# A change to a kernel

A Trainium2 kernel in raw Bass. Each change is traced through the code before it is run; then its result is given, and at the end why.

## The inputs

From the reference program:

~~~python
D_MODEL = 1024
BATCH = 1
SEQ = 256
DEPTH = 4
N_MIXERS = 3
BLK = 128
D_FF = 2816
PLE_DIM = 256
LN_EPS = 1e-5
ROPE_THETA = 10000.0
DEEPNORM_ALPHA = (2 * DEPTH) ** 0.25
DEEPNORM_BETA = (8 * DEPTH) ** -0.25
SB_HEADS = 16
SB_HEAD_DIM = 64
SWA_Q_HEADS = 16
SWA_KV_HEADS = 2
SWA_HEAD_DIM = 64
SWA_WINDOW = 128
DIL_HEADS = 16
DIL_HEAD_DIM = 64
DIL_GROUPS = ((128, 1), (512, 4), (2048, 16))
N_SB = (DEPTH + 2) // 3
N_SWA = (DEPTH + 1) // 3
N_DIL = DEPTH // 3
NEG_INF = -1e30
kernel_name = 'hybrid_interleaved_sb_swa_dilated_macaron'
_drawn_inputs = setup_inputs
def setup_inputs(seed: int = 0) -> dict:
    key = jax.random.key(seed)
    ks = jax.random.split(key, 18)
    f32 = jnp.float32
    def nrm(k, shape, scale):
        return jax.random.normal(k, shape, f32) * scale
    sb_w = SB_HEADS * SB_HEAD_DIM
    swa_in = (SWA_Q_HEADS + 2 * SWA_KV_HEADS) * SWA_HEAD_DIM
    swa_w = SWA_Q_HEADS * SWA_HEAD_DIM
    dil_in = len(DIL_GROUPS) * 3 * DIL_HEADS * DIL_HEAD_DIM
    dil_w = DIL_HEADS * DIL_HEAD_DIM
    return {
        'x': nrm(ks[0], (BATCH, SEQ, D_MODEL), 1.0),
        'p': nrm(ks[1], (DEPTH, BATCH, SEQ, PLE_DIM), 1.0),
        'ffn1_w_in': nrm(ks[2], (DEPTH, D_MODEL, 2 * D_FF), D_MODEL ** -0.5),
        'ffn1_w_out': nrm(ks[3], (DEPTH, D_FF, D_MODEL), D_FF ** -0.5 * DEEPNORM_BETA),
        'ffn2_w_in': nrm(ks[4], (DEPTH, D_MODEL, 2 * D_FF), D_MODEL ** -0.5),
        'ffn2_w_out': nrm(ks[5], (DEPTH, D_FF, D_MODEL), D_FF ** -0.5 * DEEPNORM_BETA),
        'ln_g': 1.0 + nrm(ks[6], (DEPTH, 3, D_MODEL), 0.02),
        'ln_b': nrm(ks[7], (DEPTH, 3, D_MODEL), 0.02),
        'sb_w_in': nrm(ks[8], (N_SB, D_MODEL, 3 * sb_w), D_MODEL ** -0.5),
        'sb_w_out': nrm(ks[9], (N_SB, sb_w, D_MODEL), sb_w ** -0.5 * DEEPNORM_BETA),
        'swa_w_in': nrm(ks[10], (N_SWA, D_MODEL, swa_in), D_MODEL ** -0.5),
        'swa_sinks': nrm(ks[11], (N_SWA, SWA_Q_HEADS), 0.5),
        'swa_w_out': nrm(ks[12], (N_SWA, swa_w, D_MODEL), swa_w ** -0.5 * DEEPNORM_BETA),
        'dil_w_in': nrm(ks[13], (N_DIL, D_MODEL, dil_in), D_MODEL ** -0.5),
        'dil_w_out': nrm(ks[14], (N_DIL, dil_w, D_MODEL), dil_w ** -0.5 * DEEPNORM_BETA),
        'ple_w_proj': nrm(ks[15], (DEPTH, PLE_DIM, D_MODEL), PLE_DIM ** -0.5),
        'ple_w_gate': nrm(ks[16], (DEPTH, D_MODEL, D_MODEL), D_MODEL ** -0.5),
    }
def setup_inputs(seed=0):
    import zlib
    import numpy as np
    out = dict(_drawn_inputs(seed))
    spreads = {}
    factors = {'swa_sinks': 24.833}
    for name, (base, spread) in spreads.items():
        noise = np.random.default_rng([zlib.crc32(name.encode()), seed]).standard_normal(out[name].shape)
        drawn = base * np.exp(spread * noise) if base else spread * noise
        out[name] = __import__('jax').numpy.asarray(drawn.astype(out[name].dtype))
    for name, factor in factors.items():
        out[name] = (out[name] * factor).astype(out[name].dtype)
    return out
~~~

## The kernel

This version passes the check below. Parts that the changes do not touch are left out, as marked.

~~~python
from contextlib import ExitStack
import concourse.bass as bass
from concourse import mybir
F32 = mybir.dt.float32
F32R = mybir.dt.float32r
I32 = mybir.dt.int32
AX = mybir.AxisListType
ALU = mybir.AluOpType
ACT = mybir.ActivationFunctionType
P = 128
D = 1024
S = 256
NT = S // P
# ... lines 14 to 16 left out
HD = 64
HALF = 8
PAIRS = HALF // 2
# ... lines 20 to 26 left out
BLK = 512
SUB = 256
NJ = (FF - BLK) // SUB
# ... lines 30 to 32 left out
NG = len(DIL)
DW = 3 * P
CLS = 4
CW = S // CLS
CONST = {}
_at = 0
for _name, _n in (("ident", P), ("lower", P), ("ones", P), ("kill", 2 * P), ("swa", 3 * P),
# ... lines 40 to 46 left out
class Signal:
    def __init__(self, sem):
        self.sem, self.place = sem, {}
    def note(self, *key):
        self.place[key] = len(self.place) + 1
    def at(self, *key):
        return self.place[key]
# ... lines 54 to 82 left out
def build_program(nc, A, out):
    ctx = ExitStack()
    with ctx:
        def sb(name, shape, dt=F32):
            return ctx.enter_context(nc.sbuf_tensor(name, shape, dt))
# ... lines 88 to 93 left out
        hth = sb("hth", [P, D // P, NT, P], F32R)
        htl = sb("htl", [P, D // P, NT, P], F32R)
        pth, ptl = hth[:, 0:2], htl[:, 0:2]
# ... lines 97 to 99 left out
        ident_r = sb("ident_r", [P, P], F32R)
        kill_r = sb("kill_r", [P, 2, P], F32R)
        lower_r = sb("lower_r", [P, P], F32R)
        ones_r = sb("ones_r", [P, P], F32R)
# ... lines 104 to 116 left out
        qT = part(NG * 4 * S).rearrange("p (g c s) -> p g c s", g=NG, c=4)
        kT = part(NG * 4 * S).rearrange("p (g c s) -> p g c s", g=NG, c=4)
        vv = part(NG * NT * BLK).rearrange("p (g t n) -> p g t n", g=NG, t=NT)
        qk = part(NT * BLK).rearrange("p (t n) -> p t n", t=NT)
        ra = part(BLK)
        rb = part(BLK)
        scores_ = part(3 * 2 * SW)
        ssc = scores_.rearrange("p (b m n) -> p b m n", b=3, m=2)
        dsc = scores_[:, 0:3 * 2 * DW].rearrange("p (b m n) -> p b m n", b=3, m=2)
        probs_ = part(2 * 2 * DW)
        eT = probs_.rearrange("p (b m n) -> p b m n", b=2, m=2)
        o = part(4 * S).rearrange("p (c t m) -> p c t m", c=4, t=NT)
        sg = arena[:, 0:NT * BLK].rearrange("p (t n) -> p t n", t=NT)
        hb = arena[:, NT * BLK:2 * NT * BLK].rearrange("p (t n) -> p t n", t=NT)
        gs, us, hs = (arena[:, (2 * NT + n) * BLK:(2 * NT + n + 1) * BLK].rearrange("p (c n) -> p c n", c=2) for n in range(3))
        eg = arena[:, 0:NT * D].rearrange("p (t n) -> p t n", t=NT)
        xn = arena[:, 0:NT * D].rearrange("p (t n) -> p t n", t=NT)
        sq = arena[:, NT * D:NT * D + D]
        q1t = qT[:, 2].rearrange("p c s -> p (c s)").rearrange("p (t n) -> p t n", t=NT)
        kvt = kT[:, 1:3].rearrange("p g c s -> p (g c s)")[:, 0:NT * 256].rearrange("p (t n) -> p t n", t=NT)
        def pair_buffer(of):
            v = of[:, 1:3].rearrange("p g c s -> p (g c s)")[:, 0:4 * 384]
            return v.rearrange("p (b h n) -> p b h n", b=2, h=2)
        sw = pair_buffer(qT)
        ssp = pair_buffer(kT)
        sa = pair_buffer(vv)
        sph, spl = (v.rearrange("p c t m -> p (c t m)").rearrange("p (b h n) -> p b h n", b=2, h=2) for v in (hth[:, 0:6], htl[:, 0:6]))
        ps = ctx.enter_context(nc.psum_tensor("ps", [P, 8, BLK], F32))
        def zpair(h):
            b = (4, 6)[h % 2]
            return ps[:, b:b + 2, 0:384]
        def sb_o(h):
            return ps[:, h // 2, h % 2 * S:(h % 2 + 1) * S]
        sb_oall = ps[:, 0:2, :].rearrange("p b (c t m) -> p (b c) t m", c=2, t=NT)
        vst = vv[:, 1:3].rearrange("p g t n -> p (g t) n")
        def by_class(of):
            return of.rearrange("p k t m -> p k (t m)").rearrange("p k (w r) -> p k r w", r=CLS)
        def classes(of):
            return of.rearrange("p k t m -> p k (t m)").rearrange("p k (r w) -> p k r w", r=CLS)
        def dil_o():
            return ps[:, 2:4, :].rearrange("p b (c r w) -> p (b c) r w", c=2, r=CLS)
        def swa_tile(t):
            return slice(t * P, (1 + 2 * t) * P)
        def swa_keys(t, sink):
            return slice(t * (P + 1), t * (P + 1) + (t + 1) * P + sink)
        def swa_z(s):
            return 6 if s == 1 else 4
        def swa_o(hh):
            return ps[:, 2 * hh:2 * hh + 2, :].rearrange("p b (c t m) -> p (b c) t m", c=2, t=NT)
        def y_bank(i, t, c):
            kind, l = stages[i][0:2]
            if kind == "mix" and mixer_of(l) != "dil":
                return (4 if c else {"sb": 2, "swa": 0}[mixer_of(l)]) + t
# ... lines 170 to 176 left out
        ident = const("ident")
        def signal(name):
            return Signal(ctx.enter_context(nc.semaphore(name)))
        def semaphore(name):
            return ctx.enter_context(nc.semaphore(name))
# ... lines 182 to 191 left out
        stored = [semaphore(f"stored{t}") for t in range(NT)]
# ... lines 193 to 199 left out
        x_new = signal("x_new")
# ... lines 201 to 206 left out
        tok_done = signal("tok_done")
# ... lines 208 to 231 left out
        NST = len(stages)
        ends = {}
        scaled = set()
        def note_stream(key, i):
            for t in range(NT):
                for c in range(2):
                    t_ready.note(key, i, t, c), th_done.note(key, i, t, c), tl_done.note(key, i, t, c)
        note_stream("x", 0)
        for kind, l, i, u0, n in stages:
# ... lines 241 to 307 left out
            for t in range(NT):
                x_new.note(i, t, 0), x_new.note(i, t, 1)
                if kind != "ple":
                    mean_done.note(i, t), xn_done.note(i, t), ssq_done.note(i, t), rstd_done.note(i, t)
            if i + 1 < NST:
                note_stream("x", i + 1)
        norm_index = {i: 3 * l + ("ffn1", "mix", "ffn2").index(kind) for kind, l, i, _, _ in stages if kind != "ple"}
        def wait(eng, sig, *key):
            eng.wait_ge(sig.sem, sig.at(*key))
        def view(ring, slot, ncol):
            return ring[:, slot, :].rearrange("p (k n) -> p k n", n=ncol)
        block = ctx.enter_context(nc.Block())
        @block.sync
        def _(sp):
            st = {"u": 0}
            def load(src, rows, cols, ncol):
                u = st["u"]
                st["u"] += 1
                if u >= RAWS:
                    sp.wait_ge(lo_done, u - RAWS + 1)
                nk = UW // ncol
                v = src.rearrange("(k p) n -> p k n", p=P)
                sp.dma_start(view(raw, u % RAWS, ncol), v[:, rows:rows + nk, cols:cols + ncol]).then_inc(landed[u % RAWS], 16)
            def ffn(l, i, win, wout):
                for col in (0, FF):
                    for k in range(0, 8, 2):
                        load(win, k, col, BLK)
                        if i == 0 and col == 0 and k == 2:
                            load_x(1)
                if i == 0:
                    sp.dma_start(consts[:, P:CONST["sink"][0]], A["consts"][:, P:]).then_inc(c_landed, 16)
                    sp.dma_start(const("sink"), A["swa_sinks"][0].partition_broadcast(P)).then_inc(p_landed, 16)
                norm_load(i)
                def down(*chunks):
                    for c in range(2):
                        for k in chunks:
                            load(wout, k, c * BLK, BLK)
                for j in range(1, NJ + 1):
                    for col in (0, FF):
                        for k in (0, 4):
                            load(win, k, BLK + (j - 1) * SUB + col, SUB)
                    if j == 1:
                        down(0), down(2)
                    elif j < NJ - 1:
                        down(2 * j)
                down(2 * NJ - 2)
                down(2 * NJ, 2 * NJ + 2)
            def load_x(t):
                sp.dma_start(x[:, t, :], A["x"][0].rearrange("(t p) n -> p t n", p=P)[:, t, :]).then_inc(x_landed[t], 16)
            def norm_load(i):
                n = norm_index[i]
                if n:
                    before = i - 1 if i - 1 in norm_index else i - 2
                    wait(sp, x_new, before, 1, 1)
                sp.dma_start(gb[:, 0, :], A["ln_g"].rearrange("l k n -> (l k) n")[n].partition_broadcast(P)).then_inc(g_landed, 16)
                sp.dma_start(gb[:, 1, :], A["ln_b"].rearrange("l k n -> (l k) n")[n].partition_broadcast(P)).then_inc(b_landed, 16)
            sp.dma_start(ident, A["consts"][:, 0:P]).then_inc(i_landed, 16)
            load_x(0)
            for kind, l, i, u0, n in stages:
# ... lines 367 to 371 left out
                elif kind == "mix":
                    name = mixer_of(l)
                    win, wout = A[f"{name}_w_in"][l // 3], A[f"{name}_w_out"][l // 3]
                    for what, hh, g in steps_of(l):
# ... lines 376 to 378 left out
                        elif what != "attn":
                            col = g * 3 * D + "qkv".index(what) * D + hh * BLK
                            if name == "sb" and what != "v":
                                for part in range(2):
                                    for k in (0, 4):
                                        load(win, k, col + part * SUB, SUB)
                            else:
                                for k in range(0, 8, 2):
                                    load(win, k, col, BLK)
                    norm_load(i)
                    y = [(k, c) for k in range(0, 8, 2) for c in range(2)]
                    if name != "dil":
                        y[0:4] = sorted(y[0:4], key=lambda kc: kc[1])
                    for k, c in y[0:4] + sorted(y[4:8], key=lambda kc: kc[1]):
                        load(wout, k, c * BLK, BLK)
                else:
                    if l:
                        wait(sp, t_ready, "p", i - 4)
                    sp.dma_start(pin[:], A["p"][l, 0].rearrange("(t p) n -> p t n", p=P)).then_inc(p_landed, 16)
                    for k in range(0, 8, 2):
                        for c in range(2):
                            load(A["ple_w_gate"][l], k, c * BLK, BLK)
                    for c in range(2):
                        load(A["ple_w_proj"][l], 0, c * BLK, BLK)
            for t in range(NT):
                wait(sp, x_new, NST - 1, t, 1)
                sp.dma_start(out[0].rearrange("(t p) n -> p t n", p=P)[:, t, :], x[:, t, :]).then_inc(stored[t], 16)
            for t in range(NT):
                sp.wait_ge(stored[t], 16)
        @block.gpsimd
        def _(pool):
            pool.memset(mhalf[:], -0.5).then_inc(mh_done, 1)
            pool.wait_ge(mh_done, 1)
            for kind, l, i, u0, n in stages:
                if kind != "ple":
                    for t in range(NT):
                        wait(pool, ssq_done, i, t)
                        pool.tensor_scalar(veps[:, t, :], ssq[:, t, :], 1.0 / D, EPS, ALU.mult, ALU.add).then_inc(mh_done, 1)
                        pool.wait_ge(mh_done, 2 + 2 * norm_index[i] + t)
                        pool.tensor_tensor(rstd[:, t, :], veps[:, t, :], mhalf[:], ALU.pow).then_inc(rstd_done.sem, 1)
        @block.scalar
        def _(act):
            st = {"u": 0, "own": 0}
            def own(ins):
                st["own"] += 1
                ins.then_inc(own_act, 1)
                act.wait_ge(own_act, st["own"])
            def split(n=1):
                for _ in range(n):
                    u = st["u"]
                    if u >= UNITS:
                        return
                    st["u"] += 1
                    act.wait_ge(landed[u % RAWS], 16 * (u // RAWS + 1))
                    if u >= RING:
                        act.wait_ge(w_used, u - RING + 1)
                    act.activation(wh[:, u % RING, :], raw[:, u % RAWS, :], ACT.Copy,
                                   scale=HD ** -0.5 if u in scaled else 1.0).then_inc(hi_done, 1)
            def stream_t(key, i, t):
                for c in range(2):
                    wait(act, t_ready, key, i, t, c)
                    act.activation(xh[:, 4 * c:4 * c + 4, t, :], ps[:, x_bank(i, t, c), :].rearrange("p (k m) -> p k m", m=P),
                                   ACT.Copy).then_inc(th_done.sem, 1)
            def hidden_t(i):
                act.wait_ge(t_ready.sem, t_ready.at("h", i))
                for t in range(NT):
                    ins = act.activation(hth[:, 0:4, t, :], ps[:, 4 + t, :].rearrange("p (c m) -> p c m", m=P), ACT.Copy)
                ins.then_inc(th_done.sem, 1)
            def hidden_hi(i, j):
                act.wait_ge(h_done.sem, h_done.at(i, j))
                act.activation(hth[:, h_slot(j):h_slot(j) + 2].rearrange("p c t m -> p c (t m)"), hs, ACT.Copy).then_inc(th_done.sem, 1)
            def silu(i, j):
                if j:
                    act.wait_ge(gs_done.sem, gs_done.at(i, j))
                    ins = act.activation(gs, gs, ACT.Silu)
                else:
                    act.wait_ge(w_used, ends["gate", i, 0])
                    for t in range(NT):
                        ins = act.activation(sg[:, t], ps[:, t, :], ACT.Silu)
                ins.then_inc(silu_done.sem, 1)
            def to(u0, n):
                split(u0 + n - st["u"])
# ... lines 461 to 472 left out
            def boundary(kind, i):
                if kind == "ple":
                    split(1)
                    act.wait_ge(w_used, ends["gate", i])
                    sigmoid(i, 1)
                    split(1)
                for t in range(NT):
                    if kind != "ple":
                        wait(act, mean_done, i, t)
                        act.activation(sq, x[:, t, :], ACT.Square, bias=nmean[:, t, :], accum_out=ssq[:, t, :]).then_inc(ssq_done.sem, 1)
                    if i + 1 < NST:
                        stream_t("x", i + 1, t)
            def copy_t(kind, i, what, hh, g):
                wait(act, t_ready, what, i, hh, g)
# ... lines 487 to 497 left out
            def dil(i, u0):
# ... lines 499 to 518 left out
                for hh in range(2):
                    b = 36 * hh
                    late = None
                    for g in range(NG):
                        for what in "qk":
# ... lines 524 to 529 left out
                            if late == ("q", 0, 2):
                                wait(act, tl_done, "x", i, 1, 1)
                                act.activation(classes(hth), by_class(xh), ACT.Copy).then_inc(xph_done.sem, 1)
# ... lines 533 to 589 left out
            def half0_out(i):
                act.wait_ge(w_used, ends["y", i] - 8)
                wait(act, o_done, i)
                act.activation(xh[:, 0:4], o, ACT.Copy).then_inc(th_done.sem, 1)
            def sb(i, u0):
                def logs(hh, h):
# ... lines 596 to 599 left out
                    own(act.activation(w, zpair(h), ACT.Abs))
                    own(act.activation(w, w, ACT.Exp, scale=-1.0))
                    act.activation(w, w, ACT.Ln, bias=1.0).then_inc(ln_done.sem, 1)
                def weights(hh, h):
                    act.wait_ge(cum_done.sem, cum_done.at(i, hh, h))
                    act.activation(sa[:, h % 2], zpair(h), ACT.Exp).then_inc(a_done.sem, 1)
# ... lines 606 to 616 left out
                    logs(hh, 3)
                    if hh == 1:
                        to(u0, 31)
                    weights(hh, 2)
                    if hh == 1:
                        to(u0, 32)
                    weights(hh, 3)
                    act.wait_ge(acc_ready.sem, acc_ready.at("o", i, hh))
                    if hh == 0:
                        act.activation(o, sb_oall, ACT.Copy).then_inc(o_done.sem, 1)
                    else:
                        act.activation(xh[:, 4:8], sb_oall, ACT.Copy).then_inc(th_done.sem, 1)
            def ple(i):
                split(2)
                wait(act, t_ready, "p", i)
                act.activation(pth[:], ps[:, 0, :].rearrange("p (c t m) -> p c t m", c=2, t=NT), ACT.Copy).then_inc(th_done.sem, 1)
                split(4)
                wait(act, acc_ready, "gate", i)
                sigmoid(i, 0)
            def sigmoid(i, t):
                act.activation(eg[:, t, :], ps[:, 4 + 2 * t:6 + 2 * t, :].rearrange("p c n -> p (c n)"),
                               ACT.Sigmoid).then_inc(sig_done.sem, 1)
            split(1)
            stream_t("x", 0, 0)
            split(3)
            stream_t("x", 0, 1)
            for kind, l, i, u0, n in stages:
                assert st["u"] == u0 + LEAD, (kind, st["u"], u0)
                if i == 1:
                    act.wait_ge(c_landed, 16)
                    act.wait_ge(p_landed, 16)
                    act.activation(ident_r[:], ident, ACT.Copy).then_inc(masks_done, 1)
                    act.activation(lower_r[:], const("lower"), ACT.Copy).then_inc(masks_done, 1)
                    act.activation(ones_r[:], const("ones"), ACT.Copy).then_inc(masks_done, 1)
                    act.activation(kill_r[:], const("kill").rearrange("p (b q) -> p b q", b=2), ACT.Copy).then_inc(masks_done, 1)
                if kind in ("ffn1", "ffn2"):
                    act.preload_act_table(ACT.Silu)
                    ffn(i, u0)
                elif kind == "mix":
                    if mixer_of(l) == "sb":
                        act.preload_act_table_set("natural_log_exp_and_others")
                    else:
                        act.preload_act_table(ACT.Exp)
                    {"sb": sb, "swa": swa, "dil": dil}[mixer_of(l)](i, u0)
                else:
                    act.preload_act_table(ACT.Sigmoid)
# ... lines 663 to 665 left out
                elif kind == "ple":
                    split(2)
                boundary(kind, i)
        @block.vector
        def _(dve):
            st = {"u": 0, "own": 0}
            def own(ins):
                st["own"] += 1
                ins.then_inc(own_dve, 1)
                dve.wait_ge(own_dve, st["own"])
            def split(n=1):
                for _ in range(n):
                    u = st["u"]
                    if u >= UNITS:
                        return
                    st["u"] += 1
                    dve.wait_ge(hi_done, u + 1)
                    if u in scaled:
                        ins = dve.scalar_tensor_tensor(wl[:, u % RING, :], raw[:, u % RAWS, :], HD ** -0.5, wh[:, u % RING, :].bitcast(F32),
                                                       ALU.mult, ALU.subtract)
                    else:
                        ins = dve.tensor_tensor(wl[:, u % RING, :], raw[:, u % RAWS, :], wh[:, u % RING, :].bitcast(F32), ALU.subtract)
                    ins.then_inc(lo_done, 1)
            def stream_t(key, i, t):
                for c in range(2):
                    wait(dve, th_done, key, i, t, c)
                    dve.tensor_tensor(xl[:, 4 * c:4 * c + 4, t, :], ps[:, x_bank(i, t, c), :].rearrange("p (k m) -> p k m", m=P),
                                      xh[:, 4 * c:4 * c + 4, t, :].bitcast(F32), ALU.subtract).then_inc(tl_done.sem, 1)
            def hidden_t(i):
                dve.wait_ge(th_done.sem, th_done.at("h", i, 0))
                for t in range(NT):
                    ins = dve.tensor_tensor(htl[:, 0:4, t, :], ps[:, 4 + t, :].rearrange("p (c m) -> p c m", m=P),
                                            hth[:, 0:4, t, :].bitcast(F32), ALU.subtract)
                ins.then_inc(tl_done.sem, 1)
            def hidden_lo(i, j):
                dve.wait_ge(th_done.sem, th_done.at("h", i, j))
                at = slice(h_slot(j), h_slot(j) + 2)
                dve.tensor_tensor(htl[:, at].rearrange("p c t m -> p c (t m)"), hs, hth[:, at].rearrange("p c t m -> p c (t m)").bitcast(F32),
                                  ALU.subtract).then_inc(tl_done.sem, 1)
            def gate_sum(i, j):
                dve.wait_ge(w_used, ends["gate", i, j])
                dve.tensor_reduce(gs, ps[:, 0:2, :].rearrange("p c (r n) -> p c n r", r=2), AX.X, ALU.add).then_inc(gs_done.sem, 1)
            def hidden(i, j):
                dve.wait_ge(w_used, ends["up", i, j])
                if j:
                    own(dve.tensor_reduce(us, ps[:, 2:4, :].rearrange("p c (r n) -> p c n r", r=2), AX.X, ALU.add))
                    dve.wait_ge(silu_done.sem, silu_done.at(i, j))
# ... lines 713 to 718 left out
            def to(u0, n):
                split(u0 + n - st["u"])
# ... lines 721 to 734 left out
            def y_wait(kind, i, t, c):
                if t == 0:
                    wait(dve, acc_ready, "y", i, c)
                else:
                    dve.wait_ge(w_used, ends["y", i] - (0 if c else 1 if kind == "ple" else 2))
            def residual(kind, i, t, c):
                y_wait(kind, i, t, c)
                h = slice(c * BLK, (c + 1) * BLK)
                return dve.scalar_tensor_tensor(x[:, t, h], x[:, t, h], ALPHA, ps[:, y_bank(i, t, c), :], ALU.mult, ALU.add,
                                                accum_out=rsum[:, t, c:c + 1])
            def center(i, t, ins):
                own(ins)
                dve.tensor_scalar(nmean[:, t, :], rsum[:, t, 0:1], rsum[:, t, 1:2], -1.0 / D, ALU.add, ALU.mult).then_inc(mean_done.sem, 1)
                wait(dve, mean_done, i, t)
# ... lines 749 to 753 left out
            def scale(i, t):
                wait(dve, xn_done, i, t)
                wait(dve, rstd_done, i, t)
                for c in range(2):
                    h = slice(c * BLK, (c + 1) * BLK)
                    dve.scalar_tensor_tensor(x[:, t, h], xn[:, t, h], rstd[:, t, :], gb[:, 1, h], ALU.mult,
                                             ALU.add).then_inc(x_new.sem, 1)
            def embed(i, t):
                for c in range(2):
                    if c == 0:
                        wait(dve, sig_done, i, t)
                    y_wait("ple", i, t, c)
                    h = slice(c * BLK, (c + 1) * BLK)
                    own(dve.tensor_tensor(eg[:, t, h], eg[:, t, h], ps[:, 2 * t + c, :], ALU.mult))
                    dve.tensor_tensor(x[:, t, h], x[:, t, h], eg[:, t, h], ALU.add).then_inc(x_new.sem, 1)
            def boundary(kind, i):
                more = i + 1 < NST
                if kind == "ple":
                    for t in range(NT):
                        embed(i, t)
                        if t == 0:
                            split(2)
                        if more:
                            stream_t("x", i + 1, t)
# ... lines 778 to 782 left out
                stream_t("x", i + 1, 0)
                center(i, 1, residual(kind, i, 1, 1))
                scale(i, 1)
                stream_t("x", i + 1, 1)
# ... lines 787 to 798 left out
            def tokens(kind, what, i, hh, g):
# ... lines 800 to 810 left out
                if what == "v" and g == 0:
                    ins = dve.tensor_copy(vv[:, 0, :, :], ps[:, pair:pair + 2, :])
# ... lines 813 to 816 left out
                if what == "kv":
                    ins = dve.tensor_copy(vv[:, 0, :, 0:P], ps[:, pair:pair + 2, P:2 * P])
                    ins.then_inc(v_done.sem, 1)
            def dil(i, u0):
# ... lines 821 to 836 left out
                for hh in range(2):
                    b = 36 * hh
                    for g in range(NG):
                        for what in "qk":
# ... lines 841 to 843 left out
                            if (what, hh, g) == ("q", 0, 2):
                                dve.tensor_copy(classes(htl), by_class(xl)).then_inc(xpl_done.sem, 1)
# ... lines 846 to 925 left out
            def half0_out(i):
                wait(dve, th_done, "o", i, 0)
                dve.tensor_tensor(xl[:, 0:4], o, xh[:, 0:4].bitcast(F32), ALU.subtract).then_inc(tl_done.sem, 1)
            def sb(i, u0):
                def soft(hh, h):
                    dve.wait_ge(ln_done.sem, ln_done.at(i, hh, h))
                    own(dve.scalar_tensor_tensor(ssp[:, h % 2], zpair(h), 0.0, sw[:, h % 2], ALU.max, ALU.add))
                    own(dve.tensor_copy(sph[:, h % 2], ssp[:, h % 2]))
                    dve.tensor_tensor(spl[:, h % 2], ssp[:, h % 2], sph[:, h % 2].bitcast(F32), ALU.subtract).then_inc(sp_done.sem, 1)
# ... lines 935 to 957 left out
                    soft(hh, 0)
                    soft(hh, 1)
                    if hh == 0:
                        summed("q", 1, 0)
                    if hh == 1:
                        tokens("sb", "v", i, 1, 0)
                        half0_out(i)
                    to(u0, b + 18 + 2 * (hh == 0))
                    soft(hh, 2)
                    soft(hh, 3)
                    if hh == 0:
                        summed("q", 1, 1)
                    else:
                        to(u0, 32)
                dve.wait_ge(th_done.sem, th_done.at("o", i, 1))
                dve.tensor_tensor(xl[:, 4:8], sb_oall, xh[:, 4:8].bitcast(F32), ALU.subtract).then_inc(tl_done.sem, 1)
            def ple(i):
                split(2)
                wait(dve, th_done, "p", i)
                dve.tensor_tensor(ptl[:], ps[:, 0, :].rearrange("p (c t m) -> p c t m", c=2, t=NT), pth[:].bitcast(F32),
                                  ALU.subtract).then_inc(tl_done.sem, 1)
                split(4)
            split(1)
            stream_t("x", 0, 0)
            split(3)
            stream_t("x", 0, 1)
            for kind, l, i, u0, n in stages:
                assert st["u"] == u0 + LEAD, (kind, st["u"], u0)
                if i == 1:
                    dve.wait_ge(c_landed, 16)
                    dve.wait_ge(p_landed, 16)
                    own(dve.tensor_scalar(nsink[:], const("sink"), -1.0, None, ALU.mult))
                if kind in ("ffn1", "ffn2"):
                    ffn(i, u0)
                elif kind == "mix":
                    {"sb": sb, "swa": swa, "dil": dil}[mixer_of(l)](i, u0)
                    to(u0, n + LEAD)
                else:
                    ple(i)
                    split(2)
                boundary(kind, i)
        @block.tensor
        def _(pe):
            st = {"u": 0}
            def three(out_, a_h, a_l, u, k, ncol, start, stop, cols=None):
                b_h = view(wh, u % RING, ncol)[:, k, :]
                b_l = view(wl, u % RING, ncol)[:, k, :]
                pe.matmul(out_, a_h, b_h, start=start, stop=False)
                pe.matmul(out_, a_h, b_l, start=False, stop=False)
                return pe.matmul(out_, a_l, b_h, start=False, stop=stop)
# ... lines 1008 to 1038 left out
            def transposes(src, n, bank, t, at=0):
                for c in range(n):
                    ins = pe.transpose(ps[:, bank + c // 4, (c % 4) * P:(c % 4 + 1) * P], src[:, at + c * P:at + (c + 1) * P], ident)
                return ins
            def stream_t(key, i, t):
                for c in range(2):
                    if i:
                        wait(pe, x_new, i - 1, t, c)
                    else:
                        pe.wait_ge(x_landed[t], 16)
                    transposes(x[:, t, :], 4, x_bank(i, t, c), t, c * BLK).then_inc(t_ready.sem, 1)
            def y_items(nunits, ah, al, banks=lambda t, c: 4 + 2 * t + c, n0=0, chunk0=0, first=True, last=True):
                items = []
                for n in range(nunits):
                    k, c = n // 2, n % 2
                    items.append(lambda t, k=k, c=c: (banks(t, c), chunk0 + 2 * k, BLK, ah, al, first and k == 0,
# ... lines 1055 to 1065 left out
            def opening(i, half1):
                def f(t, n):
                    if n == 0:
                        wait(pe, tl_done, "x", i, t, 0)
                    if n == half1:
                        wait(pe, tl_done, "x", i, t, 1)
                    if (t, n) == (0, 3):
                        stream_t("x", i, 1)
                return f
            def closing(i, more=None):
                def f(t, n):
                    if more:
                        more(t, n)
                    if (t, n) == (1, 3) and i + 1 < NST:
                        stream_t("x", i + 1, 0)
                return f
            def by_column(half, bank):
# ... lines 1083 to 1085 left out
                for c in range(2):
                    for k in range(4):
                        n = 4 * half + k
# ... lines 1089 to 1097 left out
            def ffn(i):
                run(col_items(0, BLK), True, before=opening(i, 2))
                run(col_items(2, BLK), False)
                def down(j):
                    pe.wait_ge(tl_done.sem, tl_done.at("h", i, j))
                    if j == 0:
                        run(y_items(4, hth, htl, last=False), False)
                    else:
                        run(y_items(2, hth, htl, chunk0=h_slot(j), first=False, last=False), False)
# ... lines 1107 to 1122 left out
                y0 = y_items(2, hth, htl, chunk0=h_slot(NJ - 1), first=False, last=False)
                y1 = y_items(2, hth, htl, chunk0=h_slot(NJ), first=False)
                run([y0[0], y1[0], y0[1], y1[1]], True, y=(1, 3),
                    before=closing(i, lambda t, n: wait(pe, tl_done, "h", i, NJ) if (t, n) == (0, 1) else None))
            def head_t(kind, i, what, hh, g):
                wait(pe, tok_done, what, i, hh, g)
# ... lines 1129 to 1133 left out
            def swa(i):
                def z(s):
                    if s > 1:
                        pe.wait_ge(s_done.sem, s_done.at(i, s - (1 if s > 2 else 2)))
                    for t in range(NT):
                        for m in range(2):
                            pb = slice(HD * m, HD * (m + 1))
# ... lines 1141 to 1143 left out
                def tr(s):
# ... lines 1145 to 1149 left out
                    for m in range(2):
                        for b in range(3):
                            at = b * P + (b > 0)
                            ins = pe.transpose(ps[:, 6 + m, b * P:(b + 1) * P], ssc[:, s % 3, m, at:at + P], ident)
                    ins.then_inc(t_ready.sem, 1)
                def av(s):
                    pe.wait_ge(eT_done.sem, eT_done.at(i, s))
                    hh = s // PAIRS
                    d = slice(hh * HD, (hh + 1) * HD)
                    for kb in range(2):
                        for m in range(2):
                            out_ = swa_o(hh)[HD * m:HD * (m + 1), s % PAIRS, kb:NT, :]
                            ins = pe.matmul(out_.rearrange("p t m -> p (t m)"), vv[:, 0, kb, d], eT[:, s % 2, m, 2 * kb * P:(2 + kb) * P],
# ... lines 1163 to 1165 left out
                q1 = col_items(bank_of("swa", "q", 1), BLK)
                y = y_items(8, xh, xl, banks=lambda t, c: y_bank(i, t, c))
                q0 = col_items(bank_of("swa", "q", 0), BLK)
# ... lines 1169 to 1202 left out
            def dil(i):
                def z(hh, s):
# ... lines 1205 to 1208 left out
                    for g in range(NG):
                        for r in range(2):
                            own = slice((2 * t + r) * CW, (2 * t + r + 1) * CW)
                            keys = own if g else slice(0, S)
                            at = S + CW * ((g - 1) ^ r) if g else 0
                            for m in range(2):
                                pb = slice(HD * m, HD * (m + 1))
# ... lines 1216 to 1225 left out
                def av(hh, s):
                    pe.wait_ge(eT_done.sem, eT_done.at(i, hh, s))
                    c, t = s // NT, s % NT
                    for kb in range(2):
                        for m in range(2):
                            d = slice((2 * c + m) * HD, (2 * c + m + 1) * HD)
                            out_ = ps[HD * m:HD * (m + 1), 2 + c // 2, c % 2 * S + t * P:c % 2 * S + (t + 1) * P]
                            pe.matmul(out_, vv[:, 0, kb, d], eT[:, s % 2, m, kb * P:(kb + 1) * P], start=kb == 0, stop=kb == 1)
                    for r in range(2):
                        for m in range(2):
                            d = slice((2 * c + m) * HD, (2 * c + m + 1) * HD)
                            at = c % 2 * S + t * P + r * CW
                            out_ = ps[HD * m:HD * (m + 1), 2 + c // 2, at:at + CW]
                            ins = pe.matmul(out_, vst[:, 2 * t + r, d], eT[:, s % 2, m, S + r * CW:S + (r + 1) * CW], start=False,
                                            stop=r == 1, skip_group_check=True)
                    return ins
                y = y_items(8, xh, xl)
                for hh in range(2):
                    copied = pending = None
                    for g in range(NG):
                        for what in "qk":
                            items = col_items(bank_of("dil", what, hh, g), BLK)
# ... lines 1248 to 1262 left out
                    v0, v1, v2 = (col_items(bank_of("dil", "v", hh, g), BLK, *((hth, htl) if g else (xh, xl))) for g in range(NG))
# ... lines 1264 to 1290 left out
                    for s in range(2, STEPS):
                        if s + 2 < STEPS:
                            z(hh, s + 2)
                        tr(hh, s)
                        av(hh, s - 1)
                        if s == 6:
                            pe.wait_ge(s_done.sem, s_done.at(i, hh, STEPS - 1))
                            if hh == 0:
                                q0 = col_items(bank_of("dil", "q", 1, 0), BLK)
                                run(q0[0:1], False)
                            else:
                                pe.wait_ge(tl_done.sem, tl_done.at("o", i, 0))
                                run(y[0:1], False)
                        if s == 7:
                            run(q0[1:3] if hh == 0 else y[1:3], False)
                    av(hh, STEPS - 1).then_inc(acc_ready.sem, 1)
                    run(q0[3:4] if hh == 0 else y[3:4], False)
                pe.wait_ge(tl_done.sem, tl_done.at("o", i, 1))
                run([y[4], y[6], y[5], y[7]], True, y=(1, 3), before=closing(i))
            def sb(i):
                def z(hh, h):
                    for m in range(2):
                        pb = slice(HD * m, HD * (m + 1))
                        q, k = qT[pb, 0, h, :], kT[pb, 0, h, :]
                        pe.matmul(zpair(h)[:, m, 0:S], k[:, 0:P], q, start=True, stop=False)
                        pe.matmul(zpair(h)[:, m, S:S + P], k[:, P:S], q[:, P:S], start=False, stop=False)
                    for m in range(2):
                        ins = pe.matmul(zpair(h)[:, m, :].rearrange("p (b q) -> p b q", q=P)[:, 0:3:2, :], ident_r[:], kill_r[:],
                                        start=False, stop=True)
                    ins.then_inc(acc_ready.sem, 1)
                def cum(hh, h):
                    pe.wait_ge(sp_done.sem, sp_done.at(i, hh, h))
                    for m in range(2):
                        for of in (sph, spl):
                            pe.matmul(zpair(h)[:, m, :], lower_r[:], of[:, h % 2, m, :], start=False, stop=False, skip_group_check=True)
                    for m in range(2):
                        for of in (sph, spl):
                            ins = pe.matmul(zpair(h)[:, m, P:2 * P], ones_r[:], of[:, h % 2, m, 2 * P:3 * P], start=False,
                                            stop=of is spl, skip_group_check=True)
                    ins.then_inc(cum_done.sem, 1)
                def av(hh, h):
                    pe.wait_ge(a_done.sem, a_done.at(i, hh, h))
                    for m in range(2):
                        a = sa[:, h % 2, m, :]
                        c = slice((2 * h + m) * HD, (2 * h + m + 1) * HD)
                        out_ = sb_o(h)[HD * m:HD * (m + 1), :]
                        pe.matmul(out_, vv[:, 0, 0, c], a[:, 0:S], start=True, stop=False)
                        ins = pe.matmul(out_[:, P:S], vv[:, 0, 1, c], a[:, S:S + P], start=False, stop=True)
                    return ins
                y = y_items(8, xh, xl, banks=lambda t, c: y_bank(i, t, c))
                for hh in range(2):
                    v = col_items(bank_of("sb", "v", hh), BLK)
                    if hh == 0:
                        run(v, True, before=opening(i, 2))
                        for what, part in (("q", 0), ("q", 1), ("k", 0)):
                            by_column(0, part_bank(what, 0, part))
                            by_column(1, part_bank(what, 0, part))
                        pe.wait_ge(v_done.sem, v_done.at(i, 0, 0))
                        by_column(0, part_bank("k", 0, 1))
                    else:
                        for part in range(2):
                            by_column(0, part_bank("k", 1, part))
                            by_column(1, part_bank("k", 1, part))
                        pe.wait_ge(tok_done.sem, tok_done.at("q", i, 1, 0, 1))
                        run(v[0:1], False)
                    pe.wait_ge(masks_done, 4)
                    pe.wait_ge(tok_done.sem, tok_done.at("k", i, hh, 0, hh))
                    z(hh, 0)
                    z(hh, 1)
                    if hh == 0:
# ... lines 1361 to 1385 left out
                    else:
                        run(y[2:3], False)
                    cum(hh, 3)
                    av(hh, 2)
                    av(hh, 3).then_inc(acc_ready.sem, 1)
                run([y[1], y[3]], False)
                pe.wait_ge(tl_done.sem, tl_done.at("o", i, 1))
                run([y[4], y[6], y[5], y[7]], True, y=(1, 3), before=closing(i))
            def ple(l, i):
                y = y_items(8, xh, xl)
                run(y[0:4], True, before=opening(i, 4))
                pe.wait_ge(p_landed, 16 * (l + 2))
                for t in range(NT):
                    for c in range(2):
                        ins = pe.transpose(ps[:, 0, (2 * c + t) * P:(2 * c + t + 1) * P], pin[:, t, c * P:(c + 1) * P], ident)
                ins.then_inc(t_ready.sem, 1)
                wait(pe, tl_done, "x", i, 1, 1)
                run(y[4:6], False)
                pr = y_items(2, pth, ptl, banks=lambda t, c: 2 * t + c)
                wait(pe, tl_done, "p", i)
                run(y[6:8] + pr, True, y=(1, 2, 3), before=closing(i))
            pe.wait_ge(i_landed, 16)
            stream_t("x", 0, 0)
            for kind, l, i, u0, n in stages:
                if i == 1:
                    pe.wait_ge(c_landed, 16)
                assert st["u"] == u0, (kind, st["u"], u0)
                if kind in ("ffn1", "ffn2"):
                    ffn(i)
                elif kind == "mix":
                    {"sb": sb, "swa": swa, "dil": dil}[mixer_of(l)](i)
                else:
                    ple(l, i)
def constants():
    import numpy as np
    t = np.zeros((P, CONST["sink"][0]), np.float32)
    def put(name, v):
        a, b = CONST[name]
        t[:, a:b] = v
    p, q = np.arange(P)[:, None], np.arange(P)[None, :]
    put("ident", p == q)
    put("lower", -1.0 * (p >= q))
    put("ones", -1.0)
    kill = np.where(p < q, 0.0, NEG)
    put("kill", np.concatenate([kill, kill], 1))
    key = np.arange(S)[None, :]
    def banded(ok):
        return [np.where(ok(t * P + p - key[:, 0:(t + 1) * P]), 0.0, NEG) for t in range(NT)]
# ... lines 1434 to 1436 left out
    for tile in range(NT):
        rows = []
        for r in range(2):
            mine = own + 2 * tile + r
            groups = ((0, np.arange(S)), (1 + r, mine), (2 - r, mine))
# ... lines 1442 to 1449 left out
    pos = np.arange(S, dtype=np.float32)
# ... lines 1451 to 1453 left out
    rows = lambda m: np.concatenate([m[0:P], m[P:S]], 1)
# ... lines 1455 to 1459 left out
def kernel(**inputs):
# ... lines 1461 to 1471 left out
    out = nc.dram_tensor("out_dram", (1, S, D), F32, kind="ExternalOutput").ap()
# ... lines 1473 to 1475 left out
~~~

## The check

Each version is built for the chip and then run in the instruction-level simulator with its race detector on. The run must end, and the outputs must be finite and agree with the reference within bounds. A version can fail by a data race, a semaphore race, a deadlock, NaN or inf, wrong values, a read of memory that it has not written, or a refusal by the build. The simulator fills memory that was never written with NaN and refuses most reads of bytes that still belong to an earlier tile.

## Change 1, to the kernel above

~~~diff
--- before.py
+++ after.py
@@ -136,15 +136,19 @@
         kvt = kT[:, 1:3].rearrange("p g c s -> p (g c s)")[:, 0:NT * 256].rearrange("p (t n) -> p t n", t=NT)
         def pair_buffer(of):
             v = of[:, 1:3].rearrange("p g c s -> p (g c s)")[:, 0:4 * 384]
-            return v.rearrange("p (b h n) -> p b h n", b=2, h=2)
+            return v.rearrange("p (b n) -> p b n", b=2)
         sw = pair_buffer(qT)
         ssp = pair_buffer(kT)
         sa = pair_buffer(vv)
-        sph, spl = (v.rearrange("p c t m -> p (c t m)").rearrange("p (b h n) -> p b h n", b=2, h=2) for v in (hth[:, 0:6], htl[:, 0:6]))
+        sph, spl = (v.rearrange("p c t m -> p (c t m)").rearrange("p (b n) -> p b n", b=2) for v in (hth[:, 0:6], htl[:, 0:6]))
         ps = ctx.enter_context(nc.psum_tensor("ps", [P, 8, BLK], F32))
         def zpair(h):
             b = (4, 6)[h % 2]
-            return ps[:, b:b + 2, 0:384]
+            return ps[:, b:b + 2, :].rearrange("p b n -> p (b n)")[:, 0:768]
+        def first_keys(of, m):
+            return of[:, 0:512].rearrange("p (t m q) -> p t m q", t=NT, m=2)[:, :, m, :]
+        def second_keys(of, m):
+            return of[:, 512 + m * P:512 + (m + 1) * P]
         def sb_o(h):
             return ps[:, h // 2, h % 2 * S:(h % 2 + 1) * S]
         sb_oall = ps[:, 0:2, :].rearrange("p b (c t m) -> p (b c) t m", c=2, t=NT)
@@ -1312,30 +1316,28 @@
                     for m in range(2):
                         pb = slice(HD * m, HD * (m + 1))
                         q, k = qT[pb, 0, h, :], kT[pb, 0, h, :]
-                        pe.matmul(zpair(h)[:, m, 0:S], k[:, 0:P], q, start=True, stop=False)
-                        pe.matmul(zpair(h)[:, m, S:S + P], k[:, P:S], q[:, P:S], start=False, stop=False)
-                    for m in range(2):
-                        ins = pe.matmul(zpair(h)[:, m, :].rearrange("p (b q) -> p b q", q=P)[:, 0:3:2, :], ident_r[:], kill_r[:],
-                                        start=False, stop=True)
+                        pe.matmul(first_keys(zpair(h), m), k[:, 0:P], q.rearrange("p (t q) -> p t q", t=NT), start=m == 0, stop=False)
+                        pe.matmul(second_keys(zpair(h), m), k[:, P:S], q[:, P:S], start=m == 0, stop=False)
+                    for half in (slice(0, 2 * P), slice(512, 512 + 2 * P)):
+                        ins = pe.matmul(zpair(h)[:, half], ident_r[:], kill_r[:].rearrange("p b q -> p (b q)"), start=False, stop=True)
                     ins.then_inc(acc_ready.sem, 1)
                 def cum(hh, h):
                     pe.wait_ge(sp_done.sem, sp_done.at(i, hh, h))
-                    for m in range(2):
+                    z = zpair(h)
+                    for block in (slice(0, 512), slice(512, 768)):
                         for of in (sph, spl):
-                            pe.matmul(zpair(h)[:, m, :], lower_r[:], of[:, h % 2, m, :], start=False, stop=False, skip_group_check=True)
-                    for m in range(2):
-                        for of in (sph, spl):
-                            ins = pe.matmul(zpair(h)[:, m, P:2 * P], ones_r[:], of[:, h % 2, m, 2 * P:3 * P], start=False,
-                                            stop=of is spl, skip_group_check=True)
+                            pe.matmul(z[:, block], lower_r[:], of[:, h % 2, block], start=False, stop=False, skip_group_check=True)
+                    for of in (sph, spl):
+                        ins = pe.matmul(z[:, 256:512], ones_r[:], of[:, h % 2, 512:768], start=False, stop=of is spl, skip_group_check=True)
                     ins.then_inc(cum_done.sem, 1)
                 def av(hh, h):
                     pe.wait_ge(a_done.sem, a_done.at(i, hh, h))
                     for m in range(2):
-                        a = sa[:, h % 2, m, :]
+                        a = sa[:, h % 2]
                         c = slice((2 * h + m) * HD, (2 * h + m + 1) * HD)
                         out_ = sb_o(h)[HD * m:HD * (m + 1), :]
-                        pe.matmul(out_, vv[:, 0, 0, c], a[:, 0:S], start=True, stop=False)
-                        ins = pe.matmul(out_[:, P:S], vv[:, 0, 1, c], a[:, S:S + P], start=False, stop=True)
+                        pe.matmul(out_.rearrange("p (t q) -> p t q", t=NT), vv[:, 0, 0, c], first_keys(a, m), start=True, stop=False)
+                        ins = pe.matmul(out_[:, P:S], vv[:, 0, 1, c], second_keys(a, m), start=False, stop=True)
                     return ins
                 y = y_items(8, xh, xl, banks=lambda t, c: y_bank(i, t, c))
                 for hh in range(2):
~~~

### Trace

1. The hunks in order.
- `pair_buffer` gives [P, 2, 768] in place of [P, 2, 2, 384], for `sw`, `ssp` and `sa`.
- `sph`, `spl` get the same flat form over `hth[:, 0:6]` and `htl[:, 0:6]`.
- `zpair(h)` becomes 768 contiguous columns starting at bank 4 or 6: all 512 of the first bank and 256 of the next.
- `first_keys` and `second_keys` are new views over such a row.
- `z`: new output views, `start=m == 0`, and kill applied per bank instead of per m.
- `cum`: per-bank slices, with the ones step on 256:512.
- `av`: the moving operand is taken through the new views.
- No semaphore, wait or increment changes.

2. Sizes. `of[:, 1:3]` of `qT` is 2*4*256 = 2048 columns, cut to 4*384 = 1536, so b=2 leaves n=768. `hth[:, 0:6]` is 6*2*128 = 1536, also 2*768. `ps[:, 4:6, :]` merges to 1024 columns because the banks are adjacent in the tensor, then is cut to 768. The total space is unchanged.

3. The column map. `first_keys` views 0:512 as (t, m, q): t0m0 at 0:128, t0m1 at 128:256, t1m0 at 256:384, t1m1 at 384:512. `second_keys` puts m0 at 512:640 and m1 at 640:768. Flat column 512 is column 0 of the second bank. Does any matmul output straddle banks? The first matmul for m=0 touches 0:128 and 256:384, and for m=1 128:256 and 384:512, all in bank 4. The second touches 0:128 or 128:256 of bank 5. The cum blocks are 0:512 and 512:768. No output crosses 512, and the widest is exactly 512 columns.

4. Flags in `z`, run for h=0. The m=0 first matmul has start=True: bank 4's bits clear, and columns 0:128 and 256:384 are written. The m=0 second matmul has start=True in bank 5, columns 0:128. The m=1 first matmul has start=False into 128:256 and 384:512, whose bits were cleared. The Trainium skill's PSUM page states that such a write overwrites where the bit is clear, and names `first_mm` on only the first matmul of a bank, with disjoint columns, as a working idiom. The m=1 second matmul overwrites 128:256 of bank 5 the same way. Had m=1 kept start=True, m=0's bits would have been lost and the kill matmul would have replaced its scores; `start=m == 0` prevents that. No stale values survive in the 768 columns.

5. Would the check object to start=False on columns that no start covered? The passing line `pe.matmul(zpair(h)[:, m, S:S + P], ..., start=False, stop=False)` wrote columns 256:384 after a start over 0:256 only, without `skip_group_check`. The check therefore tolerated this form within a bank.

6. Kill. Half 0:256 holds t0 for both m: query tile 0 against key block 0, a diagonal block. Half 512:768 holds query tile 1 against key block 1, the other diagonal block. `kill_r` is [P, 2, P], and `put("kill", np.concatenate([kill, kill], 1))` fills it with two copies, so flattened it gives one copy per m. Columns 256:512 (later queries, earlier keys) need no mask and get none. The increment sits on the last kill matmul, after every write of `z`; matmuls complete in program order, so `acc_ready` covers both banks.

7. Row tiles. In `z`, q and k lie at partitions 0:64 for m=0 and 64:128 for m=1. Formerly each m had its own bank; now both write bank 4 and both write bank 5. The PSUM page warns that TensorE writes from different row tiles into one bank and quadrant collide if simultaneous. Can they be? The issue order is m0 to bank 4, m0 to bank 5, m1 to bank 4, m1 to bank 5. The TensorE page says MATMULs start and end in program order. The m1 write of bank 4 starts no earlier than the m0 write of bank 5, which needs the same rows as the m0 write of bank 4 and so streams behind it. The neighbours that can overlap closely, m0 to bank 5 and m1 to bank 4, use different banks. The m1 write of bank 5 streams behind the m1 write of bank 4 on shared rows; that write has 256 columns against 128 in the m0 write of bank 5. The interleaving separates same-bank writes, although no semaphore does. The kill matmuls use all rows. This remains the riskiest access on the chip; on this order it does not give an overlap.

8. `soft` and `logs`. `zpair(h)` is [P, 768], as are `sw[:, h % 2]`, `ssp[:, h % 2]`, `sph[:, h % 2]` and `spl[:, h % 2]`. Elementwise work keeps the column order, and all four now share the order of step 3. The `scalar_tensor_tensor` has one PSUM tensor input, which is legal. Lines 596 to 599, the head of `logs`, are left out, so the definition of `w` is not seen.

9. `cum`. `lower_r` is -1 where p >= q, a suffix sum within a key block. It must be applied to every key-0 column (0:512) and every key-1 column (512:768), and both blocks are there for `sph` and `spl`. Key-0 scores of query tile 1 must also lose the whole key-1 sum: the output z[:, 256:512] holds t1m0, t1m1 and the source 512:768 holds m0, m1, so the pairs match. Each target's bit is set by `z`, so all six matmuls add. The local name `z` shadows the function only inside `cum`.

10. Stop flags. Bank 4 gets stop=True on the last ones matmul; bank 5 gets none in `cum`, where the old loop gave each bank one. Is its group left open? Its group was closed by the kill with stop=True, and the later writes carry start=False with `skip_group_check=True`. The PSUM page says `last_mm` has no observable effect on hardware. What the builder does with an added write of this kind is not printed; nothing shown makes it a refusal.

11. `av`. `a = sa[:, h % 2]` is written flat by `weights` from `zpair(h)`. `first_keys(a, m)` is [P, 2, 128], queries 0 to 255 in order, against an output viewed as [64, 2, 128]. `second_keys(a, m)` is [P, 128] into `out_[:, P:S]`. Stationary operands and output partitions are unchanged, so the head order is kept.

12. Added footprint: columns 384:512 of banks 4 and 6. Readers and writers of the pair already span both banks, and `cum_done`, `sp_done` and `a_done` still order them. Earlier users' waits before `z` are partly in left-out lines. Printed ones such as `tok_done.at("k", i, hh, 0, hh)` are unchanged; old start=True already cleared whole banks there.

13. Weighing: every block maps consistently through scores, softplus, suffix sum, weights and output, and the shared-bank start flags follow the stated rule. The riskiest new access is m=1's start=False write beside m=0 in one bank, closed by `start=m == 0` and by the interleaved issue order. Residual doubt lies in row-tile checking and in bank 5's missing stop. The forecast is a pass.

Verdict before the run: it passes the check (chance of passing: 84 in 100).

### Result

The version failed with a data race.

~~~text
PsumBankConflict: PSUM bank conflict (core 0): PE WRITE(ps) and the earlier PE WRITE(ps) both use PSUM bank 4, partitions 0-31, and nothing orders them: the earlier instruction is PE instruction #1137 and engine PE is only synchronized with PE instructions through #1120. PSUM collision: two Tensor Engine matmuls from different row tiles (stationary operands at SBUF partitions 0 and 64, tiling mode 64x128) write the same PSUM bank quadrant (partitions 0-127 and 0-127) without ordering. The PE array runs different row tiles of one tiling mode concurrently; on trn2 this is NRT error 1004 (PSUM_COLLISION) at 4 or more fp32 columns per matmul and silently wrong sums at 1-2 columns.
Prior Instruction I-9292 :  PE Matmult wait:S[tok_done]>=3 out=[dt.float32@ps_set+2048:[[4096, 128], [256, 2], [1, 128]]] in=[dt.float32@arena_set:[[16140, 64], [1, 256]], dt.float32@arena_set+3072:[[16140, 64], [1, 128]]] start_tensor_calc=True stop_tensor_calc=False tile_size=(64, 128) tile_position=(0, 0) 
Current Instruction I-9294 :  PE Matmult out=[dt.float32@ps_set+2176:[[4096, 128], [256, 2], [1, 128]]] in=[dt.float32@arena_set+1032960:[[16140, 64], [1, 256]], dt.float32@arena_set+1036032:[[16140, 64], [1, 128]]] start_tensor_calc=False stop_tensor_calc=False tile_size=(64, 128) tile_position=(64, 0) 
~~~

## Why change 1 failed

Another version passed the same check. Against the failing version (the hunks that bear on the fault; 7 others are left out):

~~~diff
--- before.py
+++ after.py
@@ -136,19 +136,15 @@
         kvt = kT[:, 1:3].rearrange("p g c s -> p (g c s)")[:, 0:NT * 256].rearrange("p (t n) -> p t n", t=NT)
         def pair_buffer(of):
             v = of[:, 1:3].rearrange("p g c s -> p (g c s)")[:, 0:4 * 384]
-            return v.rearrange("p (b n) -> p b n", b=2)
+            return v.rearrange("p (b h n) -> p b h n", b=2, h=2)
         sw = pair_buffer(qT)
         ssp = pair_buffer(kT)
         sa = pair_buffer(vv)
-        sph, spl = (v.rearrange("p c t m -> p (c t m)").rearrange("p (b n) -> p b n", b=2) for v in (hth[:, 0:6], htl[:, 0:6]))
+        sph, spl = (v.rearrange("p c t m -> p (c t m)").rearrange("p (b h n) -> p b h n", b=2, h=2) for v in (hth[:, 0:6], htl[:, 0:6]))
         ps = ctx.enter_context(nc.psum_tensor("ps", [P, 8, BLK], F32))
         def zpair(h):
             b = (4, 6)[h % 2]
-            return ps[:, b:b + 2, :].rearrange("p b n -> p (b n)")[:, 0:768]
-        def first_keys(of, m):
-            return of[:, 0:512].rearrange("p (t m q) -> p t m q", t=NT, m=2)[:, :, m, :]
-        def second_keys(of, m):
-            return of[:, 512 + m * P:512 + (m + 1) * P]
+            return ps[:, b:b + 2, 0:384]
         def sb_o(h):
             return ps[:, h // 2, h % 2 * S:(h % 2 + 1) * S]
         sb_oall = ps[:, 0:2, :].rearrange("p b (c t m) -> p (b c) t m", c=2, t=NT)
@@ -1316,28 +1316,30 @@
                     for m in range(2):
                         pb = slice(HD * m, HD * (m + 1))
                         q, k = qT[pb, 0, h, :], kT[pb, 0, h, :]
-                        pe.matmul(first_keys(zpair(h), m), k[:, 0:P], q.rearrange("p (t q) -> p t q", t=NT), start=m == 0, stop=False)
-                        pe.matmul(second_keys(zpair(h), m), k[:, P:S], q[:, P:S], start=m == 0, stop=False)
-                    for half in (slice(0, 2 * P), slice(512, 512 + 2 * P)):
-                        ins = pe.matmul(zpair(h)[:, half], ident_r[:], kill_r[:].rearrange("p b q -> p (b q)"), start=False, stop=True)
+                        pe.matmul(zpair(h)[:, m, 0:S], k[:, 0:P], q, start=True, stop=False)
+                        pe.matmul(zpair(h)[:, m, S:S + P], k[:, P:S], q[:, P:S], start=False, stop=False)
+                    for m in range(2):
+                        ins = pe.matmul(zpair(h)[:, m, :].rearrange("p (b q) -> p b q", q=P)[:, 0:3:2, :], ident_r[:], kill_r[:],
+                                        start=False, stop=True)
                     ins.then_inc(acc_ready.sem, 1)
                 def cum(hh, h):
                     pe.wait_ge(sp_done.sem, sp_done.at(i, hh, h))
-                    z = zpair(h)
-                    for block in (slice(0, 512), slice(512, 768)):
+                    for m in range(2):
                         for of in (sph, spl):
-                            pe.matmul(z[:, block], lower_r[:], of[:, h % 2, block], start=False, stop=False, skip_group_check=True)
-                    for of in (sph, spl):
-                        ins = pe.matmul(z[:, 256:512], ones_r[:], of[:, h % 2, 512:768], start=False, stop=of is spl, skip_group_check=True)
+                            pe.matmul(zpair(h)[:, m, :], lower_r[:], of[:, h % 2, m, :], start=False, stop=False, skip_group_check=True)
+                    for m in range(2):
+                        for of in (sph, spl):
+                            ins = pe.matmul(zpair(h)[:, m, P:2 * P], ones_r[:], of[:, h % 2, m, 2 * P:3 * P], start=False,
+                                            stop=of is spl, skip_group_check=True)
                     ins.then_inc(cum_done.sem, 1)
                 def av(hh, h):
                     pe.wait_ge(a_done.sem, a_done.at(i, hh, h))
                     for m in range(2):
-                        a = sa[:, h % 2]
+                        a = sa[:, h % 2, m, :]
                         c = slice((2 * h + m) * HD, (2 * h + m + 1) * HD)
                         out_ = sb_o(h)[HD * m:HD * (m + 1), :]
-                        pe.matmul(out_.rearrange("p (t q) -> p t q", t=NT), vv[:, 0, 0, c], first_keys(a, m), start=True, stop=False)
-                        ins = pe.matmul(out_[:, P:S], vv[:, 0, 1, c], second_keys(a, m), start=False, stop=True)
+                        pe.matmul(out_, vv[:, 0, 0, c], a[:, 0:S], start=True, stop=False)
+                        ins = pe.matmul(out_[:, P:S], vv[:, 0, 1, c], a[:, S:S + P], start=False, stop=True)
                     return ins
                 y = y_items(8, xh, xl, banks=lambda t, c: y_bank(i, t, c))
                 for hh in range(2):
~~~

In `z`, m=0 takes `pb` 0:64 and m=1 takes 64:128, so each m's 64-row contraction sits in its own row tile. The failing layout mixes both in one bank. `first_keys(zpair(h), 0)` and `first_keys(zpair(h), 1)` start at columns 0 and 128 of bank 4 for an even h. The message shows this: outputs at `ps_set+2048` (4 × 512) and `ps_set+2176`, stationary operands at SBUF partitions 0 and 64, `tile_position=(0, 0)` and `(64, 0)`. No wait separates I-9292 from I-9294. The only matmul `z` issues between them is m=0's `second_keys` into bank 5, and the checker counts PE as synchronized only through #1120, before #1137.

The rule is in the message and on the PSUM page: row tiles of one tiling mode run concurrently, must not access one bank × quadrant at once, and software must synchronize them.

The repair is the return of `zpair` to `ps[:, b:b + 2, 0:384]` with outputs `zpair(h)[:, m, ...]`: each row tile has its own bank. That cures the hazard.

On a chip the hazard class is real (error 1004 in message and page). Whether this pair overlaps, with a bank-5 matmul of the same row tile between them, is not run.

The trace in hindsight. Step 7 asked the right question and closed it wrongly: "on this order it does not give an overlap". It took program order plus one intervening m=0 matmul as separation. The TensorE page says matmuls start and end in order, but also that row tiles run concurrently with starts about 4 ns apart, and that one matmul's drain overlaps the next one's fill. Ordered starts and ends therefore do not show that one write finishes before another begins. The PSUM page leaves the ordering to software, and step 7 itself conceded that "no semaphore does" it. With `pb` at 0 and 64 and both outputs in bank 4, the printed code showed the conflict. Bank 5 has the same pattern in the two `second_keys` matmuls; likely the same refusal, not run.

Step 4's idiom concerns `has_written` bits, so step 13 was wrong to let `start=m == 0` help close this access. Step 10's missing stop did not stop the build: the message comes from execution.

To carry over. When matmul outputs are repacked into shared PSUM banks, list each matmul's stationary start partitions with its output bank: different row tiles of one tiling mode writing one bank × quadrant need separate banks or quadrants, or a real synchronization, and issue order or another matmul between them is not one.
